# A change to a kernel

A Trainium2 kernel in raw Bass. Each change is traced through the code before it is run; then its result is given, and at the end why.

## The inputs

From the reference program:

~~~python
D_MODEL = 1024
BATCH = 1
SEQ = 256
DEPTH = 1
N_BRANCH = 4
BRANCH_W = D_MODEL // 4
POOL_WINDOWS = (2, 4, 8, 16)
POOL_GROUPS = len(POOL_WINDOWS)
POOL_GW = BRANCH_W // POOL_GROUPS
SG_HEADS = 4
SG_CHUNK = 128
SG_HD = BRANCH_W // SG_HEADS
CONV_WIDTH = 31
ATT_HEADS = 4
ATT_HD = BRANCH_W // ATT_HEADS
ATT_BLOCK = 128
COL_SIZES = (
    BRANCH_W,
    2 * BRANCH_W,
    2 * BRANCH_W,
    BRANCH_W,
    BRANCH_W,
    BRANCH_W,
    ATT_HEADS,
    N_BRANCH * D_MODEL,
)
COL_TOTAL = int(sum(COL_SIZES))
COL_SPLITS = tuple(int(i) for i in np.cumsum(COL_SIZES)[:-1])
N_EXPERTS = 64
TOP_K = 6
N_GROUPS = 8
TOPK_GROUPS = 4
EXPERT_FF = 256
SHARED_FF = 256
ROUTE_SCALE = 2.5
MOE_CHUNK = 128
EPS = 1e-6
N_MOD = 6
kernel_name = "hybrid_pool_sgmlp_conformer_fox_moe_adaln"
_drawn_inputs = setup_inputs
def setup_inputs(seed: int = 0) -> dict:
    key = jax.random.key(seed)
    ks = jax.random.split(key, 32)
    f32 = jnp.float32
    n = lambda i, shape: jax.random.normal(ks[i], shape, dtype=f32)
    L, D, E = DEPTH, D_MODEL, N_EXPERTS
    return {
        "x": n(0, (BATCH, SEQ, D)),
        "c": n(1, (BATCH, D)),
        "w_in": n(2, (L, D, COL_TOTAL)) * D ** -0.5,
        "b_f": 3.0 + 0.5 * n(3, (L, ATT_HEADS)),
        "pool_w": n(4, (L, POOL_GROUPS, POOL_GW, POOL_GW)) * POOL_GW ** -0.5,
        "pool_scale": 1.0 + 0.1 * n(5, (L, BRANCH_W)),
        "sg_ln_g": 1.0 + 0.1 * n(6, (L, BRANCH_W)),
        "sg_ln_b": 0.02 * n(7, (L, BRANCH_W)),
        "sg_w": n(8, (L, SG_HEADS, SG_CHUNK, SG_CHUNK)) * (0.5 * SG_CHUNK ** -0.5),
        "sg_b": 1.0 + 0.1 * n(9, (L, SG_HEADS, SG_CHUNK)),
        "conv_w": n(10, (L, CONV_WIDTH, BRANCH_W)) * CONV_WIDTH ** -0.5,
        "conv_b": 0.02 * n(11, (L, BRANCH_W)),
        "conv_ln_g": 1.0 + 0.1 * n(12, (L, BRANCH_W)),
        "conv_ln_b": 0.02 * n(13, (L, BRANCH_W)),
        "w_branch": n(14, (L, N_BRANCH, BRANCH_W, D)) * BRANCH_W ** -0.5,
        "w_out": n(15, (L, D, D)) * D ** -0.5,
        "mix_norm_g": 1.0 + 0.1 * n(16, (L, D)),
        "ffn_norm_g": 1.0 + 0.1 * n(17, (L, D)),
        "ada_w": n(18, (L, D, N_MOD * D)) * (0.5 * D ** -0.5),
        "ada_b": 0.02 * n(19, (L, N_MOD * D)),
        "router_w": n(20, (L, D, E)) * D ** -0.5,
        "router_bias": 0.01 * n(21, (L, E)),
        "exp_w1": n(22, (L, E, D, EXPERT_FF)) * D ** -0.5,
        "exp_w3": n(23, (L, E, D, EXPERT_FF)) * D ** -0.5,
        "exp_w2": n(24, (L, E, EXPERT_FF, D)) * EXPERT_FF ** -0.5,
        "shared_w1": n(25, (L, D, SHARED_FF)) * D ** -0.5,
        "shared_w3": n(26, (L, D, SHARED_FF)) * D ** -0.5,
        "shared_w2": n(27, (L, SHARED_FF, D)) * SHARED_FF ** -0.5,
        "final_norm_g": 1.0 + 0.1 * n(28, (D,)),
    }
def setup_inputs(seed=0):
    import zlib
    import numpy as np
    out = dict(_drawn_inputs(seed))
    spreads = {}
    factors = {'sg_ln_g': 3.095, 'sg_ln_b': 26.535, 'conv_b': 3.527, 'conv_ln_b': 3.761}
    for name, (base, spread) in spreads.items():
        noise = np.random.default_rng([zlib.crc32(name.encode()), seed]).standard_normal(out[name].shape)
        drawn = base * np.exp(spread * noise) if base else spread * noise
        out[name] = __import__('jax').numpy.asarray(drawn.astype(out[name].dtype))
    for name, factor in factors.items():
        out[name] = (out[name] * factor).astype(out[name].dtype)
    return out
~~~

## The kernel

This version passes the check below. Parts that the changes do not touch are left out, as marked.

~~~python
from contextlib import ExitStack
import concourse.bass as bass
from concourse import mybir
F32 = mybir.dt.float32
I32 = mybir.dt.int32
BF16 = mybir.dt.bfloat16
ALU = mybir.AluOpType
ACT = mybir.ActivationFunctionType
AX = mybir.AxisListType.X
P = 128
D = 1024
T = 256
TB = T // P
KD = D // P
BW = 256
NB = 4
HEADS = 4
HD = BW // HEADS
TAPS = 31
E = 64
TOPK = 6
GROUPS = 8
TOPG = 4
ROUTE_SCALE = 2.5
FF = 256
CAP = 64
PAIRS = E // 2
MAX_PASS = T // CAP
EPS = 1e-6
NEG = -1e30
COL = {"pool": 0, "sg_u": 256, "sg_v": 512, "conv_a": 768, "conv_g": 1024, "q": 1280, "k": 1536,
       "v": 1792, "f": 2048, "gate": 2052}
RING_PAIRS = 2
SLOTS = 6 * RING_PAIRS
UNIT = 2048
MIX = ["conv_g", "conv_a", "q", "k", "v", "sg_v", "sg_u", "pool"]
CONV_AT = 4
LAG = 3
N_GATE = 16
def unit_plan():
    units = [("ada", i) for i in range(8)] + [("mix", i) for i in range(8)]
    for g in range(N_GATE):
        if g % 4 == 3:
            units.append(("branch", g // 4))
        units += [("gate", g), ("ada", 8 + g)]
    units += [("out", i) for i in range(4)] + [("sw1", 0), ("sw3", 0), ("sw2", 0)]
    return units
UNITS = unit_plan()
SLOT = {u: i % SLOTS for i, u in enumerate(UNITS)}
BEFORE = {u: UNITS[i - SLOTS] for i, u in enumerate(UNITS) if i >= SLOTS}
FILLS = {u: i // SLOTS for i, u in enumerate(UNITS)}
CONST = {"ident": 128, "rows4": 128, "bias_sel": 24 * 32, "upper": 128, "strict": 128, "ones": 256,
         "mask": 384, "inv": 512, "iota": 64, "thr": 3}
C_AT, C_W = {}, 0
# ... lines 55 to 57 left out
C_EARLY = C_AT["upper"]
PARAM = {"c": 8, "mix_g": 8, "pool_scale": 2, "conv_b": 2, "conv_g": 2, "conv_beta": 2,
         "conv_w": 2 * TAPS, "b_f": 1}
P_AT, P_W = {}, 0
# ... lines 62 to 64 left out
MISC = {"wf": KD * HEADS, "sg_w": HEADS * P, "pool_w": 2 * P, "sg_g": BW, "sg_beta": BW, "sg_bias": 2 * T}
M_AT, M_W = {}, 0
# ... lines 67 to 69 left out
OUT_BANK = [6, 7, 4, 5]
def decoder_layer(nc, a, out):
    with ExitStack() as ctx:
        def sb(name, shape, dt=F32):
            return ctx.enter_context(nc.sbuf_tensor(name, shape, dt))
        def sem(name):
            return ctx.enter_context(nc.semaphore(name))
        def carver(region, size):
            at = [0]
            def carve(*shape, parts=P):
                n = 1
                for d in shape:
                    n *= d
                flat = region[0:parts, at[0]:at[0] + n]
                at[0] += n
                assert at[0] <= size, (at[0], size)
                if len(shape) == 1:
                    return flat
                names = "abcd"[:len(shape)]
                pattern = "p (" + " ".join(names) + ") -> p " + " ".join(names)
                return flat.rearrange(pattern, **{x: d for x, d in zip(names, shape)})
            return carve
# ... lines 92 to 114 left out
        wsum = sb("wsum", [P, TB])
# ... lines 116 to 119 left out
        def mi(name, pattern, **kw):
            return misc[:, M_AT[name]:M_AT[name] + MISC[name]].rearrange(pattern, **kw)
# ... lines 122 to 127 left out
        PAD = TAPS - 1
        PP = 16
        KA = HD + 2
# ... lines 131 to 150 left out
        c5 = carver(reg5, W5)
# ... lines 152 to 154 left out
        c6 = carver(reg6, W6)
# ... lines 156 to 167 left out
        fz = sig[0:HEADS, 3:5, :].rearrange("p a t -> p (a t)")[:, 0:3 * T].rearrange("p (r t) -> p r t", r=3)
        c6 = carver(reg6, W6)
        c6(NB * 2 * T + 2 * T)
        take = c6(TB * P).bitcast(BF16).rearrange("p (b t s) -> p b t s", b=2, t=TB)
        gtake = c6(2, TB, P)
        xg = c6(2, KD, P)
        turned = c6(2, 4, P)
        y_sb = c6(D)
        c5 = carver(reg5, W5)
        sg1, th, hid = c5(FF), c5(FF), c5(FF)
        c6 = carver(reg6, NB * 2 * T)
        score, sel, gt = c6(TB, E), c6(TB, E), c6(TB, E)
        eq, pre, picked = c6(TB, E), c6(TB, E), c6(TB, E)
        top = c6(TB, GROUPS, 8)
        gs, gt_g, eq_g, pre_g = (c6(TB, GROUPS) for _ in range(4))
        EP = E + 4
        pos = c6(TB, EP)
        gates = c6(TB, EP)
        hid_s = c6(TB, FF)
        hT_flat = hT[:, :, :].rearrange("p k t -> p (k t)")
        parts = [r.bitcast(BF16).rearrange("p (b d) -> p b d", b=TB)
                 for r in (reg3[:, 0:D], reg4[:, D:2 * D], hT_flat[:, 0:D])]
        hidT_s = hT_flat[:, D:D + 2 * T].rearrange("p (b j t) -> p b j t", b=TB, j=2)
        bank = [ctx.enter_context(nc.psum_tensor(f"bank{i}", [P, 512], F32)) for i in range(8)]
        B_UNIT = [0, 1]
        B_ADA, B_CAST = 2, 3
        B_OUT = [0, 1, 2, 3]
        B_GATH, B_HID, B_Y = 4, 5, [6, 7]
# ... lines 196 to 199 left out
        w2_used = [sem(f"w2_used{r}") for r in range(RING_PAIRS)]
        names = """x_in const_in par_in ada_b_in misc_in late_in v_step a_step p_step
# ... lines 202 to 207 left out
            gb_done merged_done branch_done part2_done cast_done cast_read out_mm
            x2_done x2_sq x2_var x2_rstd h2_done h2T_done h2T_read
            part_done rest_done sc_mm score_done picked_done rank_done npass_done sh_done sh_sig sh_hid sh_T sh_TT
            take_raw take_built gathered gath_read sig1_done th_done hid_done turn_done turn_read
            y0_done y_read pos_next sum_done x3_done x3_sq x3_var x3_rstd fin_done stored""".split()
        S = {n: sem(n) for n in names}
        unit_read = [sem(f"unit_read{b}") for b in range(2)]
        def cn(name, lo=0, hi=None):
            at = C_AT[name]
            return const[:, at + lo:at + (CONST[name] if hi is None else hi)]
        def pr(name, lo=0, hi=None):
            at = P_AT[name]
            return par[:, at + lo:at + (PARAM[name] if hi is None else hi)]
        ident = cn("ident")
        def unit(u):
            return ring[:, SLOT[u], :]
        def linker(eng, s):
            count = [0]
            def link(ins):
                count[0] += 1
                ins.then_inc(s, 1)
                eng.wait_ge(s, count[0])
            return link
        def source(u):
# ... lines 232 to 244 left out
        def used_up(u):
            kind, i = u
            return {"ada": (S["ada_done"], i + 1), "mix": (S["unit_done"], i + 1), "gate": (S["unit_done"], 9 + i),
                    "branch": (S["branch_done"], 4 * i + 4), "out": (S["out_mm"], 4)}[kind]
# ... lines 249 to 294 left out
            def fill(t, value, count):
                pool.memset(t, value).then_inc(S["zero_done"], 1)
                pool.wait_ge(S["zero_done"], count)
# ... lines 298 to 315 left out
        def _(act):
# ... lines 317 to 323 left out
            for tb in range(TB):
                link(act.activation(junk[:, :], x_sb[:, tb, :], ACT.Square, accum_out=ssq[:, tb:tb + 1]))
            act.activation(ssq[:, 2:4], ssq[:, 0:2], ACT.Copy, scale=1.0 / D).then_inc(S["x_sq"], 1)
            act.wait_ge(S["x_var"], 1)
            act.activation(rstd[:, 2:4], rstd[:, 0:2], ACT.Sqrt).then_inc(S["x_rstd"], 1)
# ... lines 329 to 334 left out
            for k in range(4, KD):
                act.activation(hT[:, k, :], bank[4 + k // 2][:, (k % 2) * 256:(k % 2 + 1) * 256], ACT.Identity,
                               bias=s_c[:, k:k + 1], scale=a_c[:, k:k + 1]).then_inc(S["h_done"], 1)
            def read_unit(i):
                act.wait_ge(S["unit_done"], i + 1)
            def ub(i):
                return bank[B_UNIT[i % 2]]
            read_unit(0)
            act.activation(sig_c[:, :, :].rearrange("p j t -> p (j t)"), ub(0)[:, :], ACT.Sigmoid)\
               .then_inc(unit_read[0], 1)
            act.wait_ge(S["f_read"], 2)
            link(act.activation(fz[:, 2, :], fz[:, 1, :], ACT.Exp, scale=-1.0))
            act.activation(fz[:, 1, :], fz[:, 2, :], ACT.Ln, bias=1.0).then_inc(S["exp_f"], 1)
            read_unit(2)
            act.wait_ge(S["zero_done"], 6)
            for h in range(HEADS):
                lo = 64 * (h % 2)
                ins = act.activation(qa[0:HD, h, :], ub(2)[lo:lo + HD, (h // 2) * T:(h // 2 + 1) * T], ACT.Copy,
                                     scale=HD ** -0.5)
                ins.then_inc(unit_read[0] if h == HEADS - 1 else S["q_done"], 1)
            read_unit(3)
            for h in range(HEADS):
                lo = 64 * (h % 2)
                ins = act.activation(ka[0:HD, h, :], ub(3)[lo:lo + HD, (h // 2) * T:(h // 2 + 1) * T], ACT.Copy)
                ins.then_inc(unit_read[1] if h == HEADS - 1 else S["k_done"], 1)
            act.wait_ge(S["cum_done"], 2)
            act.dma_start(qa[HD:HD + 1, :, :], fz[:, 0:1, :]).then_inc(S["cum_rows"], 16)
            act.dma_start(ka[HD + 1:HD + 2, :, :], fz[:, 1:2, :]).then_inc(S["cum_rows"], 16)
            read_unit(4)
            act.activation(v_sb[:, :, :].rearrange("p b c -> p (b c)"), ub(4)[:, :], ACT.Copy)\
               .then_inc(unit_read[0], 1)
            def exps(h):
                act.wait_ge(S["logit_done"], 3 * (h + 1))
                for qb in range(2):
                    lo, n = (0, P) if qb == 0 else (P, T)
                    act.activation(prob[:, h, lo:lo + n], logit[:, h % 2, lo:lo + n], ACT.Exp,
                                   bias=nmax[:, h, qb:qb + 1], accum_out=psum_p[:, h, qb:qb + 1])\
                       .then_inc(S["exp_done"], 1)
            def probs_turned(h):
                act.wait_ge(S["pT_done"], h + 1)
                act.activation(probT[:, h, :], bank[4 + h][:, 0:384], ACT.Copy).then_inc(S["pT_read"], 1)
# ... lines 376 to 400 left out
            def cast_out(m):
                act.wait_ge(S["cast_done"], m + 1)
                if m == 0:
                    act.wait_ge(S["sg_y"], 1)
                which, cols = m // 2, slice((m % 2) * 512, (m % 2 + 1) * 512)
                if which != 2:
                    act.activation([gate_m, shift_f, None, gate_f][which][:, cols], bank[B_CAST][:, :], ACT.Copy)\
                       .then_inc(S["cast_read"], 1)
# ... lines 409 to 441 left out
            def h_part(i):
                act.activation(parts[i], h2, ACT.Copy).then_inc(S["part_done"], 1)
# ... lines 444 to 463 left out
            with act.Fori(0, passes) as ps:
                with act.Fori(0, PAIRS // RING_PAIRS) as it:
                    for r in range(RING_PAIRS):
# ... lines 467 to 469 left out
                        def copy_gathered(q):
                            act.wait_ge(S["gathered"], 2 * n + (3 + q))
                            act.activation(xg[:, nxt, 4 * q:4 * q + 4, :].rearrange("p k s -> p (k s)"),
                                           bank[B_GATH][:, :], ACT.Copy).then_inc(S["gath_read"], 1)
                        copy_gathered(0)
                        act.wait_ge(w13_used[r], use + 2)
                        act.activation(sg1[:, :], bank[B_HID][:, 0:FF], ACT.Sigmoid).then_inc(S["sig1_done"], 1)
                        copy_gathered(1)
                        act.wait_ge(S["turn_done"], n + 1)
                        act.activation(turned[:, r, :, :].rearrange("p k s -> p (k s)"), bank[B_HID][:, :], ACT.Copy)\
                           .then_inc(S["turn_read"], 1)
            for tb in range(TB):
                for k in (2 * tb, 2 * tb + 1):
                    cols = slice((k % 2) * 512, (k % 2 + 1) * 512)
                    act.wait_ge(S["x3_done"], k + 1)
                    act.activation(junk[:, cols], x_sb[:, tb, cols], ACT.Square, accum_out=ssq[:, k:k + 1])\
                       .then_inc(S["x3_sq"], 1)
                act.wait_ge(S["x3_var"], tb + 1)
                act.activation(rstd[:, 10 + tb:11 + tb], rstd[:, 8 + tb:9 + tb], ACT.Sqrt).then_inc(S["x3_rstd"], 1)
        @block.vector
        def _(dve):
            link = linker(dve, S["v_step"])
            dve.wait_ge(S["x_sq"], 1)
            link(dve.tensor_scalar(rstd[:, 0:2], ssq[:, 2:4], EPS, None, ALU.add))
            dve.reciprocal(rstd[:, 0:2], rstd[:, 0:2]).then_inc(S["x_var"], 1)
            dve.wait_ge(S["c_sig"], 1)
            link(dve.tensor_tensor(cact[:, :], csig[:, :], pr("c"), ALU.mult))
            dve.tensor_copy(crep[:, :, :], cact[:, :].unsqueeze(2).to_broadcast([P, KD, 32])).then_inc(S["c_rep"], 1)
            dve.wait_ge(S["x_rstd"], 1)
            for tb in range(TB):
# ... lines 500 to 543 left out
            def mask_and_max(h):
                dve.wait_ge(S["logits_done"], h + 1)
                if h >= 2:
                    dve.wait_ge(S["exp_done"], 2 * (h - 1))
                dve.tensor_tensor(logit[:, h % 2, :], bank[4 + h][:, 0:384], cn("mask"), ALU.add)\
                   .then_inc(S["logit_done"], 1)
                dve.wait_ge(S["logit_done"], 3 * h + 1)
                for qb in range(2):
                    lo, n = (0, P) if qb == 0 else (P, T)
                    dve.tensor_reduce(nmax[:, h, qb:qb + 1], logit[:, h % 2, lo:lo + n], AX, ALU.max, negate=True)\
                       .then_inc(S["logit_done"], 1)
            def normalise(h):
                dve.wait_ge(S["exp_done"], 2 * (h + 1))
                link(dve.reciprocal(rden[:, h, :], psum_p[:, h, :]))
                for qb in range(2):
                    lo, n = (0, P) if qb == 0 else (P, T)
                    dve.tensor_scalar(prob[:, h, lo:lo + n], prob[:, h, lo:lo + n], rden[:, h, qb:qb + 1], None, ALU.mult)\
                       .then_inc(S["prob_done"], 1)
# ... lines 562 to 569 left out
            def gelu_inner(t, z):
                link(dve.tensor_tensor(t, z, z, ALU.mult))
                link(dve.tensor_scalar(t, t, 1.5957691216057308 * 0.044715, 1.5957691216057308, ALU.mult, ALU.add))
                return dve.tensor_tensor(t, t, z, ALU.mult)
# ... lines 574 to 611 left out
            def conv_norm_1():
                dve.wait_ge(S["csum_done"], 1)
                link(dve.tensor_scalar(mean_c[:, :], bank[7][:, 0:T], 1.0 / BW, None, ALU.mult))
                for j in range(2):
                    link(dve.tensor_tensor(conv[:, j, :], conv[:, j, :], mean_c[:, :], ALU.subtract))
                dve.tensor_tensor(sq_c[:, :, :], conv[:, :, :], conv[:, :, :], ALU.mult).then_inc(S["conv_c"], 1)
            def conv_norm_2():
                dve.wait_ge(S["cvar_done"], 1)
                link(dve.tensor_scalar(rs_c[:, :], bank[6][:, 0:T], 1.0 / BW, EPS, ALU.mult, ALU.add))
                dve.reciprocal(rs_c[:, :], rs_c[:, :]).then_inc(S["conv_var"], 1)
            def merge(g):
                dc, n = g // 4, g % 4
                dve.wait_ge(S["branch_done"], g + 1)
                dst = merged[:, 2 * dc:2 * dc + 2, :].rearrange("p k t -> p (k t)")
                o = dst if n == 0 else gb[:, :]
                if n and 3 * dc + n > 1:
                    dve.wait_ge(S["merged_done"], 3 * dc + n - 1)
                dve.tensor_tensor(o, bank[4 + g % 2][:, :], sig[:, g % (LAG + 2), :], ALU.mult).then_inc(S["gb_done"], 1)
                if n:
                    dve.wait_ge(S["gb_done"], g + 1)
                    dve.tensor_tensor(dst, dst, gb[:, :], ALU.add).then_inc(S["merged_done"], 1)
            def scale_rows(hf):
                cols = slice(hf * 512, (hf + 1) * 512)
                dve.wait_ge(S["cast_done"], 5 + hf)
                dve.wait_ge(S["late_in"], 48)
                dve.scalar_tensor_tensor(out=scale_f[:, cols], in0=bank[B_CAST][:, :], scalar=1.0, in1=scale_f[:, cols],
                                         op0=ALU.add, op1=ALU.mult).then_inc(S["cast_read"], 1)
# ... lines 639 to 672 left out
            def pick(vals, n, k, m_gt, m_eq, m_pre):
                for tb in range(TB):
                    link(dve.max(top8[:, tb, :], vals[:, tb, :]))
                kth = top8[:, :, k - 1:k].to_broadcast([P, TB, n])
                link(dve.tensor_tensor(m_gt, vals, kth, ALU.is_gt))
                link(dve.tensor_tensor(m_eq, vals, kth, ALU.is_equal))
                link(dve.tensor_reduce(need[:, :], m_gt, AX, ALU.add))
                link(dve.tensor_scalar(need[:, :], need[:, :], -1.0, float(k), ALU.mult, ALU.add))
                for tb in range(TB):
                    link(dve.tensor_tensor_scan(m_pre[:, tb, :], cn("ones", 0, n), m_eq[:, tb, :], 0.0, ALU.mult, ALU.add))
                link(dve.tensor_tensor(m_pre, m_pre, need[:, :].unsqueeze(2).to_broadcast([P, TB, n]), ALU.is_le))
                link(dve.tensor_tensor(m_eq, m_eq, m_pre, ALU.mult))
                return dve.tensor_tensor(m_gt, m_gt, m_eq, ALU.add)
# ... lines 686 to 694 left out
            link(dve.tensor_tensor(sel[:, :, :].rearrange("p b (g i) -> p (b g) i", g=GROUPS),
                                   sel[:, :, :].rearrange("p b (g i) -> p (b g) i", g=GROUPS),
                                   gt_g[:, :, :].rearrange("p b g -> p (b g)").unsqueeze(2).to_broadcast([P, TB * GROUPS, 8]),
                                   ALU.add))
            pick(sel[:, :, :], E, TOPK, picked[:, :, :], eq[:, :, :], pre[:, :, :]).then_inc(S["picked_done"], 1)
            dve.wait_ge(S["picked_done"], 1)
            link(dve.tensor_tensor(gt[:, :, :], score[:, :, :], picked[:, :, :], ALU.mult))
            link(dve.tensor_reduce(wsum[:, :], gt[:, :, :], AX, ALU.add))
            link(dve.reciprocal(wsum[:, :], wsum[:, :]))
            link(dve.tensor_scalar(wsum[:, :], wsum[:, :], ROUTE_SCALE, None, ALU.mult))
            link(dve.tensor_tensor(gates[:, :, 0:E], gt[:, :, :], wsum[:, :].unsqueeze(2).to_broadcast([P, TB, E]), ALU.mult))
            link(dve.tensor_copy(gates[:, :, E:EP], gates[:, :, 0:4]))
            dve.wait_ge(S["rank_done"], 1)
            link(dve.scalar_tensor_tensor(out=pos[:, :, 0:E], in0=bank[4][:, 0:TB * E].rearrange("p (b e) -> p b e", b=TB),
                                          scalar=1.0, in1=picked[:, :, :], op0=ALU.add, op1=ALU.mult))
# ... lines 710 to 713 left out
            link(dve.tensor_reduce(most[:, :], over[:, :], AX, ALU.add))
            dve.tensor_scalar(n_pass[:, :], most[:, :], 1.0, None, ALU.add).then_inc(S["npass_done"], 1)
            iota = cn("iota").unsqueeze(1).to_broadcast([P, 2, CAP])
            def build(b, first, dyn, count):
                for tb in range(TB):
                    sl = bass.ds(first, 2) if dyn else slice(first, first + 2)
                    pp = pos[:, tb, sl].unsqueeze(2).to_broadcast([P, 2, CAP])
                    dve.tensor_tensor(take[:, b, tb, :].rearrange("p (e s) -> p e s", e=2), iota, pp, ALU.is_equal)\
                       .then_inc(S["take_raw"], 1)
                for tb in range(TB):
                    sl = bass.ds(first, 2) if dyn else slice(first, first + 2)
                    gg = gates[:, tb, sl].unsqueeze(2).to_broadcast([P, 2, CAP])
                    dve.wait_ge(S["take_raw"], count * 2 + (tb + 1))
                    dve.tensor_tensor(gtake[:, b, tb, :].rearrange("p (e s) -> p e s", e=2),
                                      take[:, b, tb, :].rearrange("p (e s) -> p e s", e=2), gg, ALU.mult)\
                       .then_inc(S["take_built"], 1)
            build(0, 0, False, 0)
            build(1, 2, False, 1)
            for tb in range(TB):
                dve.wait_ge(S["sh_sig"], tb + 1)
                link(dve.tensor_tensor(hid_s[:, tb, :], hid_s[:, tb, :], bank[5 + tb][:, 0:FF], ALU.mult))
                dve.tensor_tensor(hid_s[:, tb, :], hid_s[:, tb, :], bank[5 + tb][:, FF:2 * FF], ALU.mult)\
                   .then_inc(S["sh_hid"], 1)
            link(dve.memset(turned[:, 1, 2:4, :], 0.0))
            dve.memset(y_sb[:, :], 0.0).then_inc(S["y_read"], 2)
            passes = dve.value_load(n_pass[0:1, 0:1], min_val=1, max_val=MAX_PASS)
            with dve.Fori(0, passes) as ps:
                with dve.Fori(0, PAIRS // RING_PAIRS) as it:
                    for r in range(RING_PAIRS):
                        use = ps * (PAIRS // RING_PAIRS) + it
                        n = use * RING_PAIRS + r
                        dve.wait_ge(S["sig1_done"], n + 1)
                        dve.tensor_tensor(th[:, :], sg1[:, :], bank[B_HID][:, 0:FF], ALU.mult).then_inc(S["th_done"], 1)
                        dve.wait_ge(S["th_done"], n + 1)
                        dve.tensor_tensor(hid[:, :], th[:, :], bank[B_HID][:, FF:2 * FF], ALU.mult)\
                           .then_inc(S["hid_done"], 1)
                        dve.wait_ge(S["turn_done"], n + 1)
                        build(r, it * (2 * RING_PAIRS) + (2 * r + 4), True, n + 2)
                        dve.wait_ge(S["y0_done"], n + 1)
                        dve.tensor_copy(y_sb[:, 0:512], bank[B_Y[0]][:, :]).then_inc(S["y_read"], 1)
                        dve.wait_ge(w2_used[r], use + 2)
                        dve.tensor_copy(y_sb[:, 512:D], bank[B_Y[1]][:, :]).then_inc(S["y_read"], 1)
                dve.wait_ge(S["take_built"], (ps + 1) * (2 * PAIRS) + 4)
                dve.tensor_scalar(pos[:, :, :], pos[:, :, :], -float(CAP), None, ALU.add).then_inc(S["pos_next"], 1)
                dve.wait_ge(S["pos_next"], ps + 1)
            dve.wait_ge(S["final_in"], 16)
            for tb in range(TB):
                for k in (2 * tb, 2 * tb + 1):
                    cols = slice((k % 2) * 512, (k % 2 + 1) * 512)
                    dve.wait_ge(S["sum_done"], k + 1)
                    if k == 0:
                        dve.wait_ge(S["cast_read"], 8)
                    if k:
                        dve.wait_ge(S["x3_done"], k)
                    link(dve.tensor_tensor(gb[:, :], bank[B_OUT[k]][:, :], gate_f[:, cols], ALU.mult))
                    dve.tensor_tensor(x_sb[:, tb, cols], x_sb[:, tb, cols], gb[:, :], ALU.add).then_inc(S["x3_done"], 1)
                dve.wait_ge(S["x3_sq"], 2 * tb + 2)
                link(dve.tensor_tensor(rstd[:, 8 + tb:9 + tb], ssq[:, 2 * tb:1 + 2 * tb], ssq[:, 1 + 2 * tb:2 + 2 * tb], ALU.add))
                link(dve.tensor_scalar(rstd[:, 8 + tb:9 + tb], rstd[:, 8 + tb:9 + tb], 1.0 / D, EPS, ALU.mult, ALU.add))
                dve.reciprocal(rstd[:, 8 + tb:9 + tb], rstd[:, 8 + tb:9 + tb]).then_inc(S["x3_var"], 1)
                dve.wait_ge(S["x3_rstd"], tb + 1)
                for hf in range(2):
# ... lines 776 to 779 left out
        def _(pe):
            def mm(o, lhsT, rhs, start=True, stop=True):
                return pe.matmul(o, lhsT, rhs, start=start, stop=stop, skip_group_check=True)
            def ready(u):
                pe.wait_ge(landed[SLOT[u]], 16 * (FILLS[u] + 1))
            pe.wait_ge(S["const_in"], 16)
            def ada(i, b):
                u = ("ada", i)
                ready(u)
                w = unit(u).rearrange("p (k n) -> p k n", k=KD)
                cols = slice((i % 2) * 256, (i % 2 + 1) * 256)
                for k in range(KD):
                    q = 32 * (k % 4)
                    mm(bank[b][q:q + 32, cols], crep[:, k, :], w[:, k, :], start=k < 4, stop=k >= 5)
                sel_row = cn("bias_sel", i * 32, (i + 1) * 32)
                mm(bank[b][0:32, cols], sel_row, ada_b[:, :], start=False, stop=True).then_inc(S["ada_done"], 1)
# ... lines 796 to 812 left out
            def begin_unit(i, u):
                ready(u)
                if i >= 2:
                    pe.wait_ge(unit_read[i % 2], i // 2)
                return bank[B_UNIT[i % 2]], unit(u).rearrange("p (k n) -> p k n", k=KD)
            def channels(i, u):
                b, w = begin_unit(i, u)
                for m in range(2):
                    for k in range(KD):
                        ins = mm(b[:, m * T:(m + 1) * T], w[:, k, m * P:(m + 1) * P], hT[:, k, :], k == 0, k == KD - 1)
                ins.then_inc(S["unit_done"], 1)
            def tokens(i, u):
                b, w = begin_unit(i, u)
                for tb in range(TB):
                    for k in range(KD):
                        ins = mm(b[:, tb * BW:(tb + 1) * BW], hT[:, k, tb * P:(tb + 1) * P], w[:, k, :], k == 0, k == KD - 1)
                ins.then_inc(S["unit_done"], 1)
            def logits(h):
                b = bank[4 + h]
                mm(b[:, 0:P], qa[:, h, 0:P], ka[:, h, 0:P])
                mm(b[:, P:P + T], qa[:, h, P:T], ka[:, h, :]).then_inc(S["logits_done"], 1)
            def turn_probs(h):
                pe.wait_ge(S["prob_done"], 2 * h + 2)
                for q in range(3):
                    ins = pe.transpose(bank[4 + h][:, q * P:(q + 1) * P], prob[:, h, q * P:(q + 1) * P], ident)
                ins.then_inc(S["pT_done"], 1)
            pe.wait_ge(S["h_done"], 8)
            channels(0, ("mix", 0))
            channels(1, ("mix", 1))
            pe.wait_ge(S["misc_in"], 32)
            for k in range(KD):
                ins = mm(bank[7][0:HEADS, 0:T], wf[:, k, :], hT[:, k, :], k == 0, k == KD - 1)
            ins.then_inc(S["f_done"], 1)
            channels(2, ("mix", 2))
            channels(3, ("mix", 3))
            tokens(4, ("mix", 4))
            pe.wait_ge(unit_read[0], 2)
# ... lines 850 to 860 left out
            def attend():
                pe.wait_ge(unit_read[0], 3)
                for h in range(HEADS):
                    pe.wait_ge(S["pT_read"], HEADS if h == 0 else h + 1)
                    lo, c = 64 * (h % 2), (h // 2) * T
                    vh = slice(h * HD, (h + 1) * HD)
                    mm(bank[4][lo:lo + HD, c:c + P], v_sb[:, 0, vh], probT[:, h, 0:P])
                    mm(bank[4][lo:lo + HD, c + P:c + T], v_sb[:, 0, vh], probT[:, h, P:T], True, False)
                    ins = mm(bank[4][lo:lo + HD, c + P:c + T], v_sb[:, 1, vh], probT[:, h, T:T + P], False, True)
                ins.then_inc(S["av_done"], 1)
            def spatial():
                pe.wait_ge(S["vn_done"], TB)
                pe.wait_ge(S["sgw_done"], HEADS)
                for h in range(HEADS):
                    lo, c = 64 * (h % 2), (h // 2) * T
                    for tb in range(TB):
                        ins = mm(bank[5][lo:lo + HD, c + tb * P:c + (tb + 1) * P], zv[:, tb, h * HD:(h + 1) * HD],
                                 sgw[:, h, :])
                ins.then_inc(S["sg_done"], 1)
            def pool_linear():
                pe.wait_ge(S["pooled_done"], 1)
                for j in range(2):
                    ins = mm(bank[6][:, j * T:(j + 1) * T], pool_w[:, j, :], pooled[:, j, :])
                ins.then_inc(S["pool_mm"], 1)
            def channel_sum(b, src, done):
                for j in range(2):
                    ins = mm(b[:, 0:T], cn("ones", 0, P), src[:, j, :], j == 0, j == 1)
                ins.then_inc(done, 1)
            def cast(m):
                pe.wait_ge(S["part2_done"], m + 1)
                if m:
                    pe.wait_ge(S["cast_read"], m)
                mm(bank[B_CAST][:, :], cn("rows4"), part2[:, m % 2, :]).then_inc(S["cast_done"], 1)
# ... lines 894 to 981 left out
            def gather(b, q):
                for k in range(4):
                    for tb in range(TB):
                        for i in range(3):
                            ins = mm(bank[B_GATH][:, k * P:(k + 1) * P], parts[i][:, tb, 4 * q + k::KD],
                                     take[:, b, tb, :], tb == 0 and i == 0, tb == 1 and i == 2)
                ins.then_inc(S["gathered"], 1)
# ... lines 989 to 991 left out
            gather(0, 0)
            pe.wait_ge(S["gath_read"], 1)
            gather(0, 1)
            pe.wait_ge(S["sh_hid"], TB)
# ... lines 996 to 1001 left out
            for k in range(4):
                tb, hf = k // 2, k % 2
                for j in range(2):
                    ins = mm(bank[B_OUT[k]][:, :], hidT_s[:, tb, j, :],
                             unit(("sw2", 0))[:, j * D + hf * 512:j * D + (hf + 1) * 512], j == 0, False)
            ins.then_inc(w2_used[1], 1)
            def scatter(b, k, stop=False):
                tb, hf = k // 2, k % 2
                return mm(bank[B_OUT[k]][:, :], turned[:, b, 2 + tb, :], y_sb[:, hf * 512:(hf + 1) * 512], False, stop)
            passes = pe.value_load(n_pass[0:1, 0:1], min_val=1, max_val=MAX_PASS)
            with pe.Fori(0, passes) as ps:
                with pe.Fori(0, PAIRS // RING_PAIRS) as it:
                    for r in range(RING_PAIRS):
                        use = ps * (PAIRS // RING_PAIRS) + it
                        n = use * RING_PAIRS + r
                        nxt = (r + 1) % 2
                        pe.wait_ge(S["take_built"], 2 * n + 4)
                        pe.wait_ge(S["gath_read"], 2 * n + 2)
                        gather(nxt, 0)
                        pe.wait_ge(w13_landed[r], (use + 1) * 64)
                        w13 = ring[:, 6 * r:6 * r + 4, :].rearrange("p (e w) (k f) -> p e w k f", e=2, k=KD)
                        for k in range(KD):
                            for e in range(2):
                                q = CAP * e
                                ins = mm(bank[B_HID][q:q + CAP, :].rearrange("p (w f) -> p w f", w=2),
                                         xg[:, r, k, q:q + CAP], w13[:, e, :, k, :], k == 0, k == KD - 1)
                        ins.then_inc(w13_used[r], 1)
                        pe.wait_ge(S["gath_read"], 2 * n + 3)
                        gather(nxt, 1)
                        pe.wait_ge(S["y_read"], 2 * n + 2)
                        scatter(nxt, 0)
                        scatter(nxt, 1)
                        pe.wait_ge(S["hid_done"], n + 1)
                        for j in range(2):
                            pe.transpose(bank[B_HID][:, j * P:(j + 1) * P], hid[:, j::2], ident)
                        for tb in range(TB):
                            ins = pe.transpose(bank[B_HID][:, (2 + tb) * P:(3 + tb) * P], gtake[:, r, tb, :], ident)
                        ins.then_inc(S["turn_done"], 1)
                        scatter(nxt, 2)
                        scatter(nxt, 3)
                        pe.wait_ge(S["turn_read"], n + 1)
                        pe.wait_ge(w2_landed[r], (use + 1) * 32)
                        for hf in range(2):
                            for j in range(2):
                                for e in range(2):
                                    q = CAP * e
                                    ins = mm(bank[B_Y[hf]][q:q + CAP, :], turned[:, r, j, q:q + CAP],
                                             ring[:, 6 * r + 4 + e, j * D + hf * 512:j * D + (hf + 1) * 512], j == 0, j == 1)
                            ins.then_inc(w2_used[r] if hf else S["y0_done"], 1)
            last = passes * (2 * PAIRS)
            pe.wait_ge(S["y_read"], last + 2)
            for k in range(4):
                scatter(1, k, True).then_inc(S["sum_done"], 1)
def constants():
    import numpy as np
    c = {n: np.zeros((P, w), np.float32) for n, w in CONST.items()}
    i, j = np.arange(P)[:, None], np.arange(P)[None, :]
    c["ident"][:] = i == j
    c["upper"][:] = i <= j
    c["strict"][:] = i < j
    c["ones"][:] = 1
    c["rows4"][0::32] = 1
    causal = np.where(j <= i, 0, NEG).astype(np.float32)
    c["mask"][:, 0:P] = causal
    c["mask"][:, 2 * P:3 * P] = causal
    t = np.arange(T) + 1
    for g in range(4):
        c["inv"][64 * (g % 2):64 * (g % 2) + 64, (g // 2) * T:(g // 2 + 1) * T] = 1.0 / np.minimum(t, 2 ** (g + 1))
    c["iota"][:] = np.arange(CAP)
    c["thr"][:] = [CAP, 2 * CAP, 3 * CAP]
    for u in range(24):
        c["bias_sel"][u, 32 * u:32 * u + 32] = 1
    return np.concatenate([c[n] for n in CONST], 1)
def lay_out(inp):
    import numpy as np
    cols = [inp["c"][0].reshape(P, KD), inp["mix_norm_g"][0].reshape(P, KD)]
# ... lines 1078 to 1095 left out
_INS = ["x", "w_in", "w_branch", "w_out", "ffn_norm_g", "ada_w", "router_w", "router_bias", "exp_w1", "exp_w3", "exp_w2",
        "shared_w1", "shared_w3", "shared_w2", "final_norm_g"]
def kernel(**inputs):
# ... lines 1099 to 1108 left out
    aps = {n[:-5]: nc.dram_tensor(n, v.shape, mybir.dt.from_np(v.dtype), kind="ExternalInput").ap()
           for n, v in arrays.items()}
    out = nc.dram_tensor("out_dram", (1, T, D), F32, kind="ExternalOutput").ap()
# ... lines 1112 to 1115 left out
~~~

## The check

Each version is built for the chip and then run in the instruction-level simulator with its race detector on. The run must end, and the outputs must be finite and agree with the reference within bounds. A version can fail by a data race, a semaphore race, a deadlock, NaN or inf, wrong values, a read of memory that it has not written, or a refusal by the build. The simulator fills memory that was never written with NaN and refuses most reads of bytes that still belong to an earlier tile. The race detector takes semaphore waits and drains, with what follows from them, as order. Queue order serves between TensorE's matmuls and transposes, except in the row-tile case below; on another engine it does not order a compute instruction's write after an earlier compute instruction's read, whatever the distance. It also counts as data races, when nothing orders them, two engines on one PSUM bank and 32-partition quadrant, reads included; two matmuls from different row tiles of one tiling mode into one bank and quadrant; and two Pool instructions in which different Q7 cores both read or both write the same 16 partitions, the cores being counted from each operand's start partition. A wait on an engine's compute instruction covers its earlier compute instructions. Most reads of SBUF or PSUM bytes last written under another tensor's name are refused, padding included.

## Change 1, to the kernel above

~~~diff
--- before.py
+++ after.py
@@ -169,20 +169,27 @@
         c6 = carver(reg6, W6)
         c6(NB * 2 * T + 2 * T)
         take = c6(TB * P).bitcast(BF16).rearrange("p (b t s) -> p b t s", b=2, t=TB)
-        gtake = c6(2, TB, P)
         xg = c6(2, KD, P)
-        turned = c6(2, 4, P)
-        y_sb = c6(D)
+        turned = c6(2, 2, P)
+        give = c6(TB * P).bitcast(BF16).rearrange("p (b t s) -> p b t s", b=2, t=TB)
+        y_parts = c6(3 * D // 2).bitcast(BF16).rearrange("p (i d) -> p i d", i=3)
+        y_rest = [c6(512)]
+        ident_b = c6(P // 2).bitcast(BF16)
+        EP = E + 4
+        gate_parts = c6(TB * 3 * EP // 2).bitcast(BF16).rearrange("p (t i e) -> p t i e", t=TB, i=3)
+        gate_pair = c6(2 * TB * 3).bitcast(BF16).rearrange("p (b t i e) -> p b t i e", b=2, t=TB, i=3)
+        slot_gate = c6(2)
         c5 = carver(reg5, W5)
         sg1, th, hid = c5(FF), c5(FF), c5(FF)
+        y_rest.append(c5(512))
         c6 = carver(reg6, NB * 2 * T)
         score, sel, gt = c6(TB, E), c6(TB, E), c6(TB, E)
         eq, pre, picked = c6(TB, E), c6(TB, E), c6(TB, E)
         top = c6(TB, GROUPS, 8)
         gs, gt_g, eq_g, pre_g = (c6(TB, GROUPS) for _ in range(4))
-        EP = E + 4
         pos = c6(TB, EP)
         gates = c6(TB, EP)
+        gates_rest = c6(TB, EP)
         hid_s = c6(TB, FF)
         hT_flat = hT[:, :, :].rearrange("p k t -> p (k t)")
         parts = [r.bitcast(BF16).rearrange("p (b d) -> p b d", b=TB)
@@ -208,8 +215,8 @@
             gb_done merged_done branch_done part2_done cast_done cast_read out_mm
             x2_done x2_sq x2_var x2_rstd h2_done h2T_done h2T_read
             part_done rest_done sc_mm score_done picked_done rank_done npass_done sh_done sh_sig sh_hid sh_T sh_TT
-            take_raw take_built gathered gath_read sig1_done th_done hid_done turn_done turn_read
-            y0_done y_read pos_next sum_done x3_done x3_sq x3_var x3_rstd fin_done stored""".split()
+            take_built pair_gates gate_mm slot_gated gathered gath_read sig1_done th_done hid_done turn_done turn_read
+            give_read y0_done y_top y_less_top y_mid y_split pos_next sum_done ident_b_done x3_done x3_sq x3_var x3_rstd fin_done stored""".split()
         S = {n: sem(n) for n in names}
         unit_read = [sem(f"unit_read{b}") for b in range(2)]
         def cn(name, lo=0, hi=None):
@@ -342,9 +349,6 @@
             read_unit(0)
             act.activation(sig_c[:, :, :].rearrange("p j t -> p (j t)"), ub(0)[:, :], ACT.Sigmoid)\
                .then_inc(unit_read[0], 1)
-            act.wait_ge(S["f_read"], 2)
-            link(act.activation(fz[:, 2, :], fz[:, 1, :], ACT.Exp, scale=-1.0))
-            act.activation(fz[:, 1, :], fz[:, 2, :], ACT.Ln, bias=1.0).then_inc(S["exp_f"], 1)
             read_unit(2)
             act.wait_ge(S["zero_done"], 6)
             for h in range(HEADS):
@@ -352,6 +356,9 @@
                 ins = act.activation(qa[0:HD, h, :], ub(2)[lo:lo + HD, (h // 2) * T:(h // 2 + 1) * T], ACT.Copy,
                                      scale=HD ** -0.5)
                 ins.then_inc(unit_read[0] if h == HEADS - 1 else S["q_done"], 1)
+            act.wait_ge(S["f_read"], 2)
+            link(act.activation(fz[:, 2, :], fz[:, 1, :], ACT.Exp, scale=-1.0))
+            act.activation(fz[:, 1, :], fz[:, 2, :], ACT.Ln, bias=1.0).then_inc(S["exp_f"], 1)
             read_unit(3)
             for h in range(HEADS):
                 lo = 64 * (h % 2)
@@ -476,8 +483,18 @@
                         act.activation(sg1[:, :], bank[B_HID][:, 0:FF], ACT.Sigmoid).then_inc(S["sig1_done"], 1)
                         copy_gathered(1)
                         act.wait_ge(S["turn_done"], n + 1)
-                        act.activation(turned[:, r, :, :].rearrange("p k s -> p (k s)"), bank[B_HID][:, :], ACT.Copy)\
+                        act.activation(turned[:, r, :, :].rearrange("p k s -> p (k s)"), bank[B_HID][:, 0:2 * P], ACT.Copy)\
                            .then_inc(S["turn_read"], 1)
+                        act.activation(give[:, r, :, :].rearrange("p t s -> p (t s)"), bank[B_HID][:, 2 * P:4 * P], ACT.Copy)\
+                           .then_inc(S["give_read"], 1)
+                        act.wait_ge(S["y0_done"], n + 1)
+                        act.activation(y_parts[:, 0, 0:512], bank[B_Y[0]][:, :], ACT.Copy).then_inc(S["y_top"], 1)
+                        act.wait_ge(w2_used[r], use + 2)
+                        act.activation(y_parts[:, 0, 512:D], bank[B_Y[1]][:, :], ACT.Copy).then_inc(S["y_top"], 1)
+                        for hf in range(2):
+                            act.wait_ge(S["y_less_top"], 2 * n + (hf + 1))
+                            act.activation(y_parts[:, 1, hf * 512:(hf + 1) * 512], y_rest[hf], ACT.Copy)\
+                               .then_inc(S["y_mid"], 1)
             for tb in range(TB):
                 for k in (2 * tb, 2 * tb + 1):
                     cols = slice((k % 2) * 512, (k % 2 + 1) * 512)
@@ -698,12 +715,7 @@
                                    ALU.add))
             pick(sel[:, :, :], E, TOPK, picked[:, :, :], eq[:, :, :], pre[:, :, :]).then_inc(S["picked_done"], 1)
             dve.wait_ge(S["picked_done"], 1)
-            link(dve.tensor_tensor(gt[:, :, :], score[:, :, :], picked[:, :, :], ALU.mult))
-            link(dve.tensor_reduce(wsum[:, :], gt[:, :, :], AX, ALU.add))
-            link(dve.reciprocal(wsum[:, :], wsum[:, :]))
-            link(dve.tensor_scalar(wsum[:, :], wsum[:, :], ROUTE_SCALE, None, ALU.mult))
-            link(dve.tensor_tensor(gates[:, :, 0:E], gt[:, :, :], wsum[:, :].unsqueeze(2).to_broadcast([P, TB, E]), ALU.mult))
-            link(dve.tensor_copy(gates[:, :, E:EP], gates[:, :, 0:4]))
+            dve.tensor_copy(ident_b, ident).then_inc(S["ident_b_done"], 1)
             dve.wait_ge(S["rank_done"], 1)
             link(dve.scalar_tensor_tensor(out=pos[:, :, 0:E], in0=bank[4][:, 0:TB * E].rearrange("p (b e) -> p b e", b=TB),
                                           scalar=1.0, in1=picked[:, :, :], op0=ALU.add, op1=ALU.mult))
@@ -714,28 +726,37 @@
             link(dve.tensor_reduce(most[:, :], over[:, :], AX, ALU.add))
             dve.tensor_scalar(n_pass[:, :], most[:, :], 1.0, None, ALU.add).then_inc(S["npass_done"], 1)
             iota = cn("iota").unsqueeze(1).to_broadcast([P, 2, CAP])
-            def build(b, first, dyn, count):
+            def build(b, first, dyn):
                 for tb in range(TB):
                     sl = bass.ds(first, 2) if dyn else slice(first, first + 2)
                     pp = pos[:, tb, sl].unsqueeze(2).to_broadcast([P, 2, CAP])
                     dve.tensor_tensor(take[:, b, tb, :].rearrange("p (e s) -> p e s", e=2), iota, pp, ALU.is_equal)\
-                       .then_inc(S["take_raw"], 1)
-                for tb in range(TB):
-                    sl = bass.ds(first, 2) if dyn else slice(first, first + 2)
-                    gg = gates[:, tb, sl].unsqueeze(2).to_broadcast([P, 2, CAP])
-                    dve.wait_ge(S["take_raw"], count * 2 + (tb + 1))
-                    dve.tensor_tensor(gtake[:, b, tb, :].rearrange("p (e s) -> p e s", e=2),
-                                      take[:, b, tb, :].rearrange("p (e s) -> p e s", e=2), gg, ALU.mult)\
                        .then_inc(S["take_built"], 1)
-            build(0, 0, False, 0)
-            build(1, 2, False, 1)
+            def pair_gates(b, first, dyn):
+                sl = bass.ds(first, 2) if dyn else slice(first, first + 2)
+                dve.tensor_copy(gate_pair[:, b, :, :, :].rearrange("p t i e -> p (t i) e"),
+                                gate_parts[:, :, :, sl].rearrange("p t i e -> p (t i) e")).then_inc(S["pair_gates"], 1)
+            build(0, 0, False)
+            build(1, 2, False)
+            link(dve.tensor_tensor(gt[:, :, :], score[:, :, :], picked[:, :, :], ALU.mult))
+            link(dve.tensor_reduce(wsum[:, :], gt[:, :, :], AX, ALU.add))
+            link(dve.reciprocal(wsum[:, :], wsum[:, :]))
+            link(dve.tensor_scalar(wsum[:, :], wsum[:, :], ROUTE_SCALE, None, ALU.mult))
+            link(dve.tensor_tensor(gates[:, :, 0:E], gt[:, :, :], wsum[:, :].unsqueeze(2).to_broadcast([P, TB, E]), ALU.mult))
+            link(dve.tensor_copy(gates[:, :, E:EP], gates[:, :, 0:4]))
+            link(dve.tensor_copy(gate_parts[:, :, 0, :], gates[:, :, :]))
+            link(dve.tensor_tensor(gates_rest[:, :, :], gates[:, :, :], gate_parts[:, :, 0, :], ALU.subtract))
+            link(dve.tensor_copy(gate_parts[:, :, 1, :], gates_rest[:, :, :]))
+            link(dve.tensor_tensor(gate_parts[:, :, 2, :], gates_rest[:, :, :], gate_parts[:, :, 1, :], ALU.subtract))
+            pair_gates(0, 0, False)
+            pair_gates(1, 2, False)
             for tb in range(TB):
                 dve.wait_ge(S["sh_sig"], tb + 1)
                 link(dve.tensor_tensor(hid_s[:, tb, :], hid_s[:, tb, :], bank[5 + tb][:, 0:FF], ALU.mult))
                 dve.tensor_tensor(hid_s[:, tb, :], hid_s[:, tb, :], bank[5 + tb][:, FF:2 * FF], ALU.mult)\
                    .then_inc(S["sh_hid"], 1)
-            link(dve.memset(turned[:, 1, 2:4, :], 0.0))
-            dve.memset(y_sb[:, :], 0.0).then_inc(S["y_read"], 2)
+            dve.memset(give[:, 1, :, :], 0.0).then_inc(S["give_read"], 1)
+            dve.memset(y_parts[:, :, :], 0.0).then_inc(S["y_split"], 2)
             passes = dve.value_load(n_pass[0:1, 0:1], min_val=1, max_val=MAX_PASS)
             with dve.Fori(0, passes) as ps:
                 with dve.Fori(0, PAIRS // RING_PAIRS) as it:
@@ -745,14 +766,25 @@
                         dve.wait_ge(S["sig1_done"], n + 1)
                         dve.tensor_tensor(th[:, :], sg1[:, :], bank[B_HID][:, 0:FF], ALU.mult).then_inc(S["th_done"], 1)
                         dve.wait_ge(S["th_done"], n + 1)
-                        dve.tensor_tensor(hid[:, :], th[:, :], bank[B_HID][:, FF:2 * FF], ALU.mult)\
+                        dve.wait_ge(S["gate_mm"], n + 1)
+                        dve.tensor_copy(slot_gate[:, r:r + 1], bank[B_Y[0]][:, 0:1]).then_inc(S["slot_gated"], 1)
+                        dve.wait_ge(S["slot_gated"], n + 1)
+                        dve.scalar_tensor_tensor(out=hid[:, :], in0=th[:, :], scalar=slot_gate[:, r:r + 1],
+                                                 in1=bank[B_HID][:, FF:2 * FF], op0=ALU.mult, op1=ALU.mult)\
                            .then_inc(S["hid_done"], 1)
                         dve.wait_ge(S["turn_done"], n + 1)
-                        build(r, it * (2 * RING_PAIRS) + (2 * r + 4), True, n + 2)
-                        dve.wait_ge(S["y0_done"], n + 1)
-                        dve.tensor_copy(y_sb[:, 0:512], bank[B_Y[0]][:, :]).then_inc(S["y_read"], 1)
-                        dve.wait_ge(w2_used[r], use + 2)
-                        dve.tensor_copy(y_sb[:, 512:D], bank[B_Y[1]][:, :]).then_inc(S["y_read"], 1)
+                        build(r, it * (2 * RING_PAIRS) + (2 * r + 4), True)
+                        pair_gates(r, it * (2 * RING_PAIRS) + (2 * r + 4), True)
+                        for hf in range(2):
+                            cols = slice(hf * 512, (hf + 1) * 512)
+                            dve.wait_ge(S["y_top"], 2 * n + (hf + 1))
+                            dve.tensor_tensor(y_rest[hf], bank[B_Y[hf]][:, :], y_parts[:, 0, cols], ALU.subtract)\
+                               .then_inc(S["y_less_top"], 1)
+                        for hf in range(2):
+                            cols = slice(hf * 512, (hf + 1) * 512)
+                            dve.wait_ge(S["y_mid"], 2 * n + (hf + 1))
+                            dve.tensor_tensor(y_parts[:, 2, cols], y_rest[hf], y_parts[:, 1, cols], ALU.subtract)\
+                               .then_inc(S["y_split"], 1)
                 dve.wait_ge(S["take_built"], (ps + 1) * (2 * PAIRS) + 4)
                 dve.tensor_scalar(pos[:, :, :], pos[:, :, :], -float(CAP), None, ALU.add).then_inc(S["pos_next"], 1)
                 dve.wait_ge(S["pos_next"], ps + 1)
@@ -839,11 +871,11 @@
             pe.wait_ge(S["h_done"], 8)
             channels(0, ("mix", 0))
             channels(1, ("mix", 1))
+            channels(2, ("mix", 2))
             pe.wait_ge(S["misc_in"], 32)
             for k in range(KD):
                 ins = mm(bank[7][0:HEADS, 0:T], wf[:, k, :], hT[:, k, :], k == 0, k == KD - 1)
             ins.then_inc(S["f_done"], 1)
-            channels(2, ("mix", 2))
             channels(3, ("mix", 3))
             tokens(4, ("mix", 4))
             pe.wait_ge(unit_read[0], 2)
@@ -1007,7 +1039,11 @@
             ins.then_inc(w2_used[1], 1)
             def scatter(b, k, stop=False):
                 tb, hf = k // 2, k % 2
-                return mm(bank[B_OUT[k]][:, :], turned[:, b, 2 + tb, :], y_sb[:, hf * 512:(hf + 1) * 512], False, stop)
+                for i in range(3):
+                    ins = mm(bank[B_OUT[k]][:, :], give[:, b, tb, :], y_parts[:, i, hf * 512:(hf + 1) * 512],
+                             False, stop and i == 2)
+                return ins
+            pe.wait_ge(S["ident_b_done"], 1)
             passes = pe.value_load(n_pass[0:1, 0:1], min_val=1, max_val=MAX_PASS)
             with pe.Fori(0, passes) as ps:
                 with pe.Fori(0, PAIRS // RING_PAIRS) as it:
@@ -1019,6 +1055,7 @@
                         pe.wait_ge(S["gath_read"], 2 * n + 2)
                         gather(nxt, 0)
                         pe.wait_ge(w13_landed[r], (use + 1) * 64)
+                        pe.wait_ge(S["give_read"], n + 1)
                         w13 = ring[:, 6 * r:6 * r + 4, :].rearrange("p (e w) (k f) -> p e w k f", e=2, k=KD)
                         for k in range(KD):
                             for e in range(2):
@@ -1026,16 +1063,24 @@
                                 ins = mm(bank[B_HID][q:q + CAP, :].rearrange("p (w f) -> p w f", w=2),
                                          xg[:, r, k, q:q + CAP], w13[:, e, :, k, :], k == 0, k == KD - 1)
                         ins.then_inc(w13_used[r], 1)
+                        pe.wait_ge(S["y_split"], 2 * n + 2)
+                        pe.wait_ge(S["pair_gates"], n + 1)
+                        for e in range(2):
+                            q = CAP * e
+                            for tb in range(TB):
+                                for i in range(3):
+                                    ins = mm(bank[B_Y[0]][q:q + CAP, 0:1], take[:, r, tb, q:q + CAP],
+                                             gate_pair[:, r, tb, i, e:e + 1], tb == 0 and i == 0, tb == 1 and i == 2)
+                        ins.then_inc(S["gate_mm"], 1)
                         pe.wait_ge(S["gath_read"], 2 * n + 3)
                         gather(nxt, 1)
-                        pe.wait_ge(S["y_read"], 2 * n + 2)
                         scatter(nxt, 0)
                         scatter(nxt, 1)
                         pe.wait_ge(S["hid_done"], n + 1)
+                        for tb in range(TB):
+                            mm(bank[B_HID][:, (2 + tb) * P:(3 + tb) * P], take[:, r, tb, :], ident_b)
                         for j in range(2):
-                            pe.transpose(bank[B_HID][:, j * P:(j + 1) * P], hid[:, j::2], ident)
-                        for tb in range(TB):
-                            ins = pe.transpose(bank[B_HID][:, (2 + tb) * P:(3 + tb) * P], gtake[:, r, tb, :], ident)
+                            ins = pe.transpose(bank[B_HID][:, j * P:(j + 1) * P], hid[:, j::2], ident)
                         ins.then_inc(S["turn_done"], 1)
                         scatter(nxt, 2)
                         scatter(nxt, 3)
@@ -1049,7 +1094,7 @@
                                              ring[:, 6 * r + 4 + e, j * D + hf * 512:j * D + (hf + 1) * 512], j == 0, j == 1)
                             ins.then_inc(w2_used[r] if hf else S["y0_done"], 1)
             last = passes * (2 * PAIRS)
-            pe.wait_ge(S["y_read"], last + 2)
+            pe.wait_ge(S["y_split"], last + 2)
             for k in range(4):
                 scatter(1, k, True).then_inc(S["sum_done"], 1)
 def constants():
~~~

### Trace

1. The hunks in order.
- Carving: `gtake` and `y_sb` go, and `turned` shrinks to `[2,2,P]`. New in reg6 are `give`, `y_parts`, `y_rest[0]`, `ident_b`, `gate_parts`, `gate_pair` and `slot_gate`. `y_rest[1]` is in reg5 and `gates_rest` in the small reg6 carve.
- Semaphores: `take_raw` and `y_read` go; nine names are added.
- ACT: the `f_read`/Exp/Ln block moves behind the q copies.
- ACT expert loop: the bank 5 copy splits into `turned` and `give`; copies into `y_parts` 0 and 1 are added.
- DVE routing: the gates chain moves behind the static builds; `ident_b`, the bf16 gate parts and `pair_gates` are added; the memsets change.
- DVE expert loop: `slot_gate`, a gated `hid`, and the y split.
- PE: `channels(2)` before the f matmul; a three-part scatter; new waits; gate matmuls into bank 6; `take` times `ident_b`; the final wait on `y_split`.

2. Space. The small carve: 6·128 + 128 + 4·16 + 3·136 + 512 = 1880 of 2048 floats, so it fits. The large carve: 256+2048+512+256+1536+512+64+204+12+2 = 5402 floats against 4864 before, growth 2152 bytes. reg5 grows by 2048 bytes. `W5` and `W6` are in lines left out, so no total can be formed. The bitcast sizes agree: 1536 floats hold 3·1024 bf16, 204 hold 2·3·68, 12 hold 2·2·3·2.

3. Can the moved f block form a cycle? `channels(2)` waits `unit_read[0] >= 1`, raised by the sigmoid after unit 0 alone. The q copies need `unit_done >= 3` and `zero_done >= 6`; the f matmul follows `channels(2)` on PE and no longer precedes it. ACT then waits `f_read >= 2`, fed from `f_done`. `channels(3)` needs `unit_read[1] >= 1` and `tokens(4)` needs `unit_read[0] >= 2`, which the last q copy raises before ACT reaches the f wait. The DVE and Pool lines here are left out; the printed ones contain no cycle.

4. The gates. `gt`, `wsum`, `gates`, and the parts are each linked, so every same-engine read waits. `gates_rest` is written before it is read, and `pair_gates(0..1)` follow the last link. The dynamic first index peaks at 15·4 + 2 + 4 = 66, so the slice ends at 68 = EP. Both rearranges merge t and i with regular strides (204/68 and 6/2). `ident_b` is written by DVE and PE waits `ident_b_done >= 1` before the loop.

5. `pair_gates` counts. It stands at 2 after the static calls. PE at n waits n+1: 1, 2, then 3 at n=2, which is the copy made in trip 0 into buffer 0. That copy follows `turn_done >= 1`, whose PE instruction comes after trip 0's gate matmuls, so the overwrite of `gate_pair[:, 0]` is ordered. `take_built`: 4 statically, plus 2 a trip; PE's 2n+4 and the pass end's 64(ps+1)+4 still match. The rewrite of `take[:, r]` also follows `turn_done`, and the `ident_b` matmuls precede the last transpose, which carries it.

6. Does the early gate matmul collide in bank 6? It waits `y_split >= 2n+2`. At n=0 that is the memset's 2, issued after DVE's `sh_hid` reads of banks 5 and 6. Any use of bank 6 in the shared-expert transposes is in lines left out. At n=1 the value 4 needs both final subtracts of trip 0, which follow DVE's reads of banks 6 and 7. ACT's reads of those banks come before, by `y_top`. The two e groups write partitions 0–63 and 64–127, each started by `tb == 0 and i == 0`. DVE's `[:, 0:1]` read therefore finds all 128 partitions written. The y matmuls next write bank 6 after `hid_done`, which follows `slot_gated`.

7. Bank 5. `give` is read out after `turned`, so `turn_read` no longer covers it. PE now waits `give_read >= n+1` before the w13 matmuls: 1 at n=0 comes from the memset, 2 at n=1 needs ACT's first copy. ACT cannot raise it early, since its copy needs `turn_done`, behind that same wait. No second increment can stand in for the first. The wait also covers `give[:, nxt]` for the scatters.

8. The y chain at n=0: `y0_done` 1, ACT writes `y_parts[:,0]` (`y_top` 1, 2); DVE at 1 and 2 writes `y_rest` (`y_less_top` 1, 2); ACT writes part 1 (`y_mid` 1, 2); DVE writes part 2 (`y_split` 3, 4). DVE's own read of `y_rest` has no direct wait on `y_less_top`, but `y_mid` is raised only after ACT waited for it. Trip n=17: `y_top` 35 and 36, PE's next wait 38 = 2·18+2. ACT reads bank 6 before DVE does, while PE writes bank 7; no pair shares a bank.

9. Write after read on one engine: DVE rewrites `y_rest[hf]` in trip n+1 after reading it in trip n. Queue order does not serve. The rewrite waits `y_top`, behind `y0_done` of n+1, behind PE's wait on `y_split >= 2n+4`, so the earlier read is complete. `slot_gate` and `th` are reached likewise through `hid_done`, PE and the next `gate_mm` or `sig1_done`.

10. Is `y_parts` overwritten while a scatter reads it? Scatters 2 and 3 precede the y matmuls on PE, and ACT's first overwrite waits `y0_done`. The Trainium skill's TensorE page states that matmuls start and end in program order, so that completion covers the scatters. `give[:, r]` was last read in trip n-1, before `turn_done`.

11. A deadlock through the earlier `y_split` wait? With PE at trip n stopped there, DVE and ACT of trip n-1 need only `turn_done`, `y0_done` and `w2_used` of n-1, all issued. ACT's `y_mid` precedes its next `copy_gathered(0)`, and PE's `gath_read >= 2n+2` was met in trip n-1. No cycle.

12. Values. The gate matmul gives slot s the sum of take times three bf16 parts, so the fp32 gate to about 24 bits. Multiplying `hid` by it before w2 is linear and equals gating at the scatter. `take.T @ ident_b` gives [slot, token], the layout `scatter` uses as lhsT; 0 and 1 are exact in bf16. Three parts of y keep fp32 precision. Empty slots get gate 0.

13. Operands. `scalar_tensor_tensor` has a single PSUM tensor, `in1`, and an SBUF scalar; the Trainium skill's PSUM page allows at most one PSUM tensor input. Matmul pairs are bf16 with bf16 into fp32 PSUM. ACT and DVE write bf16 only to SBUF.

14. The end. `last` = 64·passes; `y_split` ends at 64·passes + 2, and the wait equals it. ACT's last `give` copy comes before its last `y_mid`, so the final `scatter(1, k)` is covered.

15. No fault followed from the printed lines. The riskiest new access is the gate column in bank 6, closed by `pe.wait_ge(S["y_split"], 2 * n + 2)` and `S["hid_done"]`. What stays open is the fit in `W5` and `W6` and the earlier tenants of those bytes. The forecast is a pass.

Verdict before the run: it passes the check (chance of passing: 81 in 100).

### Result

The version passed the check.

## Why change 1 passed

A near version failed with a data race:

~~~text
PsumBankConflict: PSUM bank conflict (core 0): Activation READ(bank5) and the earlier PE WRITE(bank5) both use PSUM bank 5, partitions 0-31, and nothing orders them: the earlier instruction is PE instruction #989 and engine Activation is only synchronized with PE instructions through #987.
Prior Instruction I-2506 :  PE Matmult out=[dt.float32@bank5_set+384:[[512, 128], [1, 128]]] in=[dt.bfloat16@reg6_set+15360:[[16568, 128], [1, 128]], dt.bfloat16@reg6_set+5248:[[16568, 128], [1, 128]]] start_tensor_calc=True stop_tensor_calc=True tile_size=(128, 128) tile_position=(0, 0)  update:S[give_mm]++1
[cut]
~~~

From that version to this one:

~~~diff
--- before.py
+++ after.py
@@ -217,5 +217,5 @@
             part_done rest_done sc_mm score_done picked_done rank_done npass_done sh_done sh_sig sh_hid sh_T sh_TT
             take_built pair_gates gate_mm slot_gated gathered gath_read sig1_done th_done hid_done turn_done turn_read
-            give_mm give_read y0_done y_top y_less_top y_mid y_split pos_next sum_done ident_b_done x3_done x3_sq x3_var x3_rstd fin_done stored""".split()
+            give_read y0_done y_top y_less_top y_mid y_split pos_next sum_done ident_b_done x3_done x3_sq x3_var x3_rstd fin_done stored""".split()
         S = {n: sem(n) for n in names}
         unit_read = [sem(f"unit_read{b}") for b in range(2)]
@@ -486,4 +486,6 @@
                         act.activation(turned[:, r, :, :].rearrange("p k s -> p (k s)"), bank[B_HID][:, 0:2 * P], ACT.Copy)\
                            .then_inc(S["turn_read"], 1)
+                        act.activation(give[:, r, :, :].rearrange("p t s -> p (t s)"), bank[B_HID][:, 2 * P:4 * P], ACT.Copy)\
+                           .then_inc(S["give_read"], 1)
                         act.wait_ge(S["y0_done"], n + 1)
                         act.activation(y_parts[:, 0, 0:512], bank[B_Y[0]][:, :], ACT.Copy).then_inc(S["y_top"], 1)
@@ -771,7 +773,5 @@
                                                  in1=bank[B_HID][:, FF:2 * FF], op0=ALU.mult, op1=ALU.mult)\
                            .then_inc(S["hid_done"], 1)
-                        dve.wait_ge(S["give_mm"], n + 1)
-                        dve.tensor_copy(give[:, r, :, :].rearrange("p t s -> p (t s)"), bank[B_HID][:, 2 * P:4 * P])\
-                           .then_inc(S["give_read"], 1)
+                        dve.wait_ge(S["turn_done"], n + 1)
                         build(r, it * (2 * RING_PAIRS) + (2 * r + 4), True)
                         pair_gates(r, it * (2 * RING_PAIRS) + (2 * r + 4), True)
@@ -1078,10 +1078,9 @@
                         scatter(nxt, 1)
                         pe.wait_ge(S["hid_done"], n + 1)
+                        for tb in range(TB):
+                            mm(bank[B_HID][:, (2 + tb) * P:(3 + tb) * P], take[:, r, tb, :], ident_b)
                         for j in range(2):
                             ins = pe.transpose(bank[B_HID][:, j * P:(j + 1) * P], hid[:, j::2], ident)
                         ins.then_inc(S["turn_done"], 1)
-                        for tb in range(TB):
-                            ins = mm(bank[B_HID][:, (2 + tb) * P:(3 + tb) * P], take[:, r, tb, :], ident_b)
-                        ins.then_inc(S["give_mm"], 1)
                         scatter(nxt, 2)
                         scatter(nxt, 3)
~~~

The place most easily broken is bank 5 (`B_HID`), which the expert loop shares among PE, ACT and DVE. In the passing version PE writes the two `take`–`ident_b` matmuls first and the two transposes last; only the last transpose carries `turn_done`. ACT waits `turn_done >= n + 1` and then reads columns 0–255 into `turned` and 256–511 into `give`, so both reads follow all four writes. PE's next writes to bank 5, in trip n+1, wait for `give_read >= n + 2` (the code's `n + 1` with that trip's own n); the memset gave the first count, and ACT's second copy of trip n raises the one that is awaited.

The near version issued the `ident_b` matmuls after `turn_done`, under `give_mm`. ACT, released by `turn_done`, read the transposes' half of bank 5 while those matmuls could still be writing the other half. The message names this: ACT is synchronized through PE #987, and the earlier write is #989, a matmul at `bank5_set+384` that updates `give_mm`. Disjoint columns do not help: the rule, in the message and on the PSUM page, is bank and 32-partition quadrant. The near version's DVE copy of bank 5 into `give` beside ACT's read looks like a likely second conflict; the printed part of its message, which is cut, reports only the PE pair.

On a chip. No chip run of this version is shown, and a pass in the simulator leaves that open.

The trace in hindsight. Steps 5, 7 and 12 decided it; step 7 did not spell out that `turn_done` sits after all four bank 5 writes, though step 5 says the `ident_b` matmuls precede the last transpose. Step 8's "no pair shares a bank" is loosely worded and holds only for accesses in flight together: at `hf` 0 DVE reads bank 6 after ACT did, and both engines use it; what holds is that `y_top` orders them. Its numbers recount: at n=17 `y_top` reaches 35 and 36, PE next waits 38. Step 2's 1880 and 5402 floats also recount. Steps 2, 3 and 6 left points open on lines left out (`W5`, `W6`, the Pool and DVE `f` lines, the shared-expert transposes); the pass settles these for the simulator.

To carry over. When one PSUM bank's result is split among several writes and readers, check that the semaphore releasing the first reader is raised by the last write into that bank and quadrant or by a later compute instruction of the same engine, whatever columns each touches, or that the later writes wait for that reader.
